# A change to a kernel

A Trainium2 kernel in raw Bass for eight cores. Each change is traced through the code before it is run; then its result is given, and at the end why.

## The inputs

From the reference program:

~~~python
D_MODEL = 1024
BATCH = 1
SEQ = 1024
DEPTH = 1
CHUNK = 64
MIX_WIDTH = D_MODEL
HG_HEADS = 4
HG_DK = 128
HG_DV = 128
HG_WIDTH = HG_HEADS * HG_DV
SW_HEADS = 8
SW_KV_HEADS = 2
SW_GROUP = SW_HEADS // SW_KV_HEADS
SW_HEAD_DIM = 64
SW_WIDTH = SW_HEADS * SW_HEAD_DIM
SW_WINDOW = 128
SW_WIN_CHUNKS = SW_WINDOW // CHUNK
IN_SIZES = (HG_HEADS * HG_DK, HG_HEADS * HG_DK, HG_WIDTH, HG_WIDTH,
            SW_WIDTH, SW_KV_HEADS * SW_HEAD_DIM, SW_KV_HEADS * SW_HEAD_DIM)
IN_OFFS = tuple(int(v) for v in np.cumsum((0,) + IN_SIZES))
IN_COLS = IN_OFFS[-1]
PEER_HEADS = 8
PEER_NKEYS = 128
PEER_NEXP = PEER_NKEYS * PEER_NKEYS
PEER_DKEY = 256
PEER_HALF = PEER_DKEY // 2
PEER_TOPK = 16
PEER_BLOCK = 128
RMS_EPS = 1e-6
kernel_name = "hymba_hgrn2_swa_peer_block"
_drawn_inputs = setup_inputs
def setup_inputs(seed: int = 0) -> dict:
    key = jax.random.key(seed)
    ks = jax.random.split(key, 13)
    f32 = jnp.float32
    nrm = lambda k, shp, sc: jax.random.normal(k, shp, f32) * sc
    return {
        "x": nrm(ks[0], (BATCH, SEQ, D_MODEL), 1.0),
        "norm1_g": 1.0 + nrm(ks[1], (DEPTH, D_MODEL), 0.02),
        "w_in": nrm(ks[2], (DEPTH, D_MODEL, IN_COLS), D_MODEL ** -0.5),
        "hg_lb_logits": nrm(ks[3], (DEPTH + 1, HG_HEADS * HG_DK), 1.0),
        "hg_norm_g": 1.0 + nrm(ks[4], (DEPTH, HG_WIDTH), 0.02),
        "sw_sinks": nrm(ks[5], (DEPTH, SW_HEADS), 0.5),
        "w_out": nrm(ks[6], (DEPTH, MIX_WIDTH, D_MODEL), MIX_WIDTH ** -0.5),
        "norm2_g": 1.0 + nrm(ks[7], (DEPTH, D_MODEL), 0.02),
        "peer_wq": nrm(ks[8], (DEPTH, D_MODEL, PEER_HEADS * PEER_DKEY), D_MODEL ** -0.5),
        "peer_subkeys": nrm(ks[9], (DEPTH, PEER_HEADS, 2, PEER_NKEYS, PEER_HALF), PEER_HALF ** -0.5),
        "peer_u": nrm(ks[10], (DEPTH, PEER_NEXP, D_MODEL), D_MODEL ** -0.5),
        "peer_v": nrm(ks[11], (DEPTH, PEER_NEXP, D_MODEL), PEER_HEADS ** -0.5),
        "final_norm_g": 1.0 + nrm(ks[12], (D_MODEL,), 0.02),
    }
def setup_inputs(seed=0):
    import zlib
    import numpy as np
    out = dict(_drawn_inputs(seed))
    spreads = {}
    factors = {'hg_norm_g': 9.397, 'sw_sinks': 24.164, 'final_norm_g': 24.101, 'norm2_g': 11.208}
    for name, (base, spread) in spreads.items():
        noise = np.random.default_rng([zlib.crc32(name.encode()), seed]).standard_normal(out[name].shape)
        drawn = base * np.exp(spread * noise) if base else spread * noise
        out[name] = __import__('jax').numpy.asarray(drawn.astype(out[name].dtype))
    for name, factor in factors.items():
        out[name] = (out[name] * factor).astype(out[name].dtype)
    return out
~~~

## The kernel

This version passes the check below. Parts that the changes do not touch are left out, as marked.

~~~python
from contextlib import ExitStack
import numpy as np
import concourse.bass as bass
from concourse import mybir
P = 128
F32 = mybir.dt.float32
U32 = mybir.dt.uint32
ALU = mybir.AluOpType
ACT = mybir.ActivationFunctionType
AX_X = mybir.AxisListType.X
NCORES = 8
D = 1024
SEQ = 1024
DC = D // P
HC = DC // 2
HG = 4
HW = HG * P
SW_HEADS, SW_KV, HD, T = 8, 2, 64, 64
GROUP = SW_HEADS // SW_KV
KV = 2 * SW_KV * HD
LEVELS = 6
PH, NKEYS, TOPK = 8, 128, 16
NHK = PH * TOPK
UNITS = PH // 2
EPS = 1e-6
LOG_FLOOR = 1e-18
ARG_CAP = 80.0
LN_SCALE = 2.0 ** -52
ROOT_START = float(0x5f3759df)
NEG = -3.0e38
SCRATCH = 4096
RING = 7
DIAGS = 8
ORDER = [3, 2, 1, 0, 7, 6, 5, 4]
XBUF = [0, 1, 1, 0, 1, 0, 2, 1]
BLOCKS = len(ORDER)
BATCHES = [slice(0, 1), slice(1, 2), slice(2, 4), slice(4, 8)]
QUARTER = [0, 1, 2, 3, 2, 3, 0, 1]
SMALL = 2 * DC + HG + GROUP + TOPK
PARTS = {"q": (0, HW), "z": (HW, HW), "i": (2 * HW, HW), "gate": (3 * HW, HW),
         "swq": (4 * HW, SW_HEADS * HD), "swkv": (4 * HW + SW_HEADS * HD, KV)}
def batch_of(column):
    return next(n for n, cols in enumerate(BATCHES) if column < cols.stop)
def is_own(n):
    return n % 4 == 0
def shape_constants():
# ... lines 47 to 57 left out
        to = u[:, None]
# ... lines 59 to 75 left out
    iota = np.tile(np.arange(TOPK, dtype=np.float32), (P, 1))
    shared = {"c_tables": np.concatenate([ident, pair, later], 1), "c_iota": iota,
              "c_levels": np.concatenate([sums.reshape(T, -1), level.reshape(T, -1)], 1)}
    return shared, np.stack([first, alibi]), np.stack([alibi, alibi])
class Steps:
    def __init__(self, eng, sem):
        self.eng, self.sem, self.n = eng, sem, 0
    def mark(self, ins):
        self.n += 1
        ins.then_inc(self.sem, 1)
        return self.n
    def until(self, n):
        self.eng.wait_ge(self.sem, n)
    def step(self, ins):
        self.until(self.mark(ins))
def row(ap, width):
    return ap.rearrange("(o n) -> o n", o=1).broadcast_to([P, width])
def inverse_root(nc, s, r, x, tmp):
    if r.shape[1] == 1:
        s.step(nc.vector.scalar_tensor_tensor(tmp, r, r, x, ALU.mult, ALU.mult))
    else:
        s.step(nc.vector.tensor_tensor(tmp, r, r, ALU.mult))
        s.step(nc.vector.tensor_tensor(tmp, tmp, x, ALU.mult))
    s.step(nc.vector.tensor_scalar(tmp, tmp, -0.5, 1.5, ALU.mult, ALU.add))
    s.step(nc.vector.tensor_tensor(r, r, tmp, ALU.mult))
def own_inverse_root(nc, s, r, x, tmp):
    bits, start = tmp.bitcast(U32), r.bitcast(U32)
    s.step(nc.vector.tensor_scalar(bits, x.bitcast(U32), 1, None, ALU.logical_shift_right))
    s.step(nc.vector.tensor_scalar(start, bits, -1.0, ROOT_START, ALU.mult, ALU.add))
    for _ in range(3):
        inverse_root(nc, s, r, x, tmp)
def build(nc, a):
    with ExitStack() as ctx:
        def sb(name, shape, dt=F32):
            return ctx.enter_context(nc.sbuf_tensor(name, shape, dt))
        def sem(name):
            return ctx.enter_context(nc.semaphore(name))
        ps = ctx.enter_context(nc.psum_tensor("ps", [P, 8, 512], F32))
# ... lines 114 to 117 left out
        tiny, unit, undo = sb("tiny", [P, 1]), sb("unit", [P, 1]), sb("undo", [P, 1])
        esink = sb("esink", [P, GROUP])
        stat, own_root = sb("stat", [P, 4, BLOCKS]), sb("own_root", [P, 2])
        lb2 = sb("lb2", [P, 2, HW])
        wzi = sb("wzi", [P, 2, DC, HW])
        pool_mem = sb("pool", [P, 3 * DC * HW + DC * KV])
        wout = sb("wout", [P, DC, D])
        wq_a_mem = sb("wq_a", [P, DC * HW])
        x_mem = sb("xblk", [P, 3 * DC * P + SMALL])
        x2 = [x_mem[:, n * DC * P:(n + 1) * DC * P].rearrange("p (c t) -> p c t", c=DC) for n in (2, 0, 1)]
        x_first, small = x_mem[:, 2 * DC * P:], x_mem[:, 3 * DC * P:]
        g1c, g2c, hgnc, sink, iota = (small[:, at:at + n] for at, n in ((0, DC), (DC, DC), (2 * DC, HG), (2 * DC + HG, GROUP), (2 * DC + HG + GROUP, TOPK)))
        ez, rz, ff, ffo, acc, kk, vp, vo, kd, kdo = (sb(n, [P, HW]) for n in ("ez", "rz", "ff", "ffo", "acc", "kk", "vp", "vo", "kd", "kdo"))
        dec, pick = sb("dec", [P, LEVELS + 1, T]), sb("pick", [P, LEVELS + 1, T])
        ke = pick[:, 0:LEVELS]
        attn = sb("attn", [P, HG, T])
        qT, kT, qb = sb("qT", [P, HG, T]), sb("kT", [P, HG, T]), sb("qb", [P, HG, T])
        state, btot = sb("state", [P, HG, P]), sb("btot", [P, HG])
        swq, kvn = sb("swq", [P, 2 * P]), sb("kvn", [P, 2, P])
        swT = sb("swT", [P, 4, P])
# ... lines 138 to 160 left out
        chunk = DC * HW
        def streamed(at, width):
            return pool_mem[:, at:at + DC * width].rearrange("p (c n) -> p c n", c=DC)
        w_q, w_gate, w_swq, w_swkv = streamed(0, HW), streamed(2 * chunk, HW), streamed(chunk, HW), streamed(3 * chunk, KV)
# ... lines 165 to 169 left out
        x_own = [x2[0], wq_a_mem[:, 0:DC * P].rearrange("p (c t) -> p c t", c=DC)]
        raw_parts = h2_a[:, 0:HW]
        natural = [wout[:, k, :] for k in range(BLOCKS)]
        pT = swT
# ... lines 174 to 179 left out
        def bank(n, k=1, parts=None):
            v = ps[:, n:n + k, :].rearrange("p a b -> p (a b)")
            return v if parts is None else v.rearrange("p (h t) -> p h t", h=parts)
        B_I, B_SUF, B_KDV, B_Q, B_S = 1, 2, 3, 6, 7
        B_PART, B_SWKV, B_QT, B_KT, B_TR, B_SC, B_PT, B_OT = (4, 6), (5, 1), (6, 5), (7, 5), (7, 2), (4, 2), (7, 3), (5, 3)
        B_D, B_LS, B_O, B_ON, B_Y, B_XT, B_H2, B_ACC = (6, 5), (4, 5), (7, 5), (6, 1), (5, 0), (4, 1), (2, 2), (4, 5)
        B_END, B_LB, B_DUP, B_BT = 0, 6, (5, 6), 6
        OWN = slice(T, P)
        def z_bank(n):
            return bank({1: 4, 6: B_Q}.get(n, 0))
        L = {n: sem(n) for n in ("x4_in wz0_in wz1_in wz2_in wz3_in wi0_in wi1_in wi2_in wi3_in lb_in q0_in q1_in gate0_in gate1_in swq_in swkv_in tables_in alibi_in "
                                 "wout_in xs_in gf_in out_sem").split()}
        x_in = [sem(f"x_in{n}") for n in range(BLOCKS)]
        nat_in = [sem(f"nat_in{n}") for n in range(BLOCKS)]
        wq_in, sk_in = ([sem(f"{name}{n}") for n in range(PH)] for name in ("wq_in", "sk_in"))
        uv_in = [sem(f"uv_in{n}") for n in range(RING)]
        S = {n: sem(n) for n in ("tab lbsm lbps lb xe dup dup_sb raw lexp ss ms rs ready xg xp z cap ex f logf suf esuf acc kd i vp stp part qg e_silu x_silu silu "
                                 "swkv kv_sb QT qT KT kT TR swT SC s p pn PT pT OT mixsw Dp E QK hs at kdv state bt bt_sb "
                                 "O osq oms ors on ON mixhg y x1 xsq xpr xms xrs xroot XT hT q_ps qn qT_ps qnT s_ps ss_sb "
                                 "H2 h2 sx gx rows gates dot diag vd fin").split()}
        act_steps, dve_steps = sem("act_steps"), sem("dve_steps")
        block = ctx.enter_context(nc.Block())
        @block.sync
        def _(sp):
            def load(to, src, done):
                sp.dma_start(to, src).then_inc(done, 16)
            def own_half_in(to, part, half):
                cs = slice(half * HC, (half + 1) * HC)
                load(to[:, cs], a["w_" + part][:, cs], L[f"{part}{half}_in"])
            def projection_in(k, part):
                for n in range(DC // 2):
                    cs = slice(2 * n, 2 * n + 2)
                    load(wzi[:, k, cs], a["w_" + part][:, cs], L[f"w{part}{n}_in"])
            def x_block(n):
                load(x2[XBUF[n]], a["xT"][ORDER[n]], x_in[n])
            def squares_input(k):
                load(natural[k], a["x"][ORDER[k]], nat_in[k])
            def queries_in(unit):
                load(wq_of[unit], a["w_query"][QUARTER[unit]], wq_in[unit])
            def keys_in(unit):
                load(skT[:, unit % 2], a["subkeysT"][:, 4 * QUARTER[unit]:4 * QUARTER[unit] + 4], sk_in[unit])
            load(x_first, a["x_first"], x_in[0])
            load(lb2[0:1].rearrange("p k n -> p (k n)"), a["hg_lb_logits"], L["lb_in"])
            projection_in(0, "z")
            squares_input(0)
            x_block(1)
            projection_in(1, "i")
            squares_input(1)
            load(tables[:].rearrange("p n t -> p (n t)"), a["c_tables"], L["tables_in"])
            load(levels[T:].rearrange("p n t -> p (n t)"), a["c_levels"], L["tables_in"])
            for half in range(2):
                own_half_in(w_q, "q", half)
                own_half_in(w_gate, "gate", half)
            load(x_own[1], a["xT"][ORDER[4]], L["x4_in"])
            load(w_swq, a["w_swq"], L["swq_in"])
            load(w_swkv, a["w_swkv"], L["swkv_in"])
# ... lines 236 to 240 left out
            load(st[:], a["alibi"][0], L["alibi_in"])
            sp.wait_ge(S["swkv"], 1)
            x_block(3)
            load(xs[0], a["x_own"][0], L["xs_in"])
# ... lines 245 to 247 left out
            keys_in(1)
            sp.wait_ge(S["part"], 2)
            for unit in range(3):
                queries_in(unit)
# ... lines 252 to 282 left out
        def _(pool):
            def scale_x(n):
                pool.wait_ge(x_in[n], 16)
                x = x2[XBUF[n]]
                nc.gpsimd.tensor_tensor(x, x, g1c.unsqueeze(2).broadcast_to([P, DC, P]), ALU.mult).then_inc(S["xp"], 1)
            def gather(s):
                if s >= RING:
                    pool.wait_ge(S["vd"], s - RING + 1)
                elif s == 0:
                    pool.wait_ge(S["q_ps"], 1)
                elif s == 2:
                    pool.wait_ge(S["q_ps"], 2)
                elif s == 4:
                    pool.wait_ge(S["swkv"], 2)
                at = lead_row[:] if s == 0 else rows[:, s // TOPK, s % TOPK:s % TOPK + 1]
                pool.indirect_dma_start(rings[s % RING], None, a["peer_uv"],
                                        bass.IndirectOffsetOnAxis(ap=at, axis=0)).then_inc(uv_in[s % RING], 16)
            pool.wait_ge(x_in[0], 16)
            scale_x(1)
            pool.wait_ge(L["x4_in"], 16)
            nc.gpsimd.tensor_tensor(x_own[1], x_own[1], g1c.unsqueeze(2).broadcast_to([P, DC, P]), ALU.mult).then_inc(S["xe"], 1)
            for n in range(2, 7):
                scale_x(n)
            for s in range(NHK):
                if s == 0:
                    pool.wait_ge(S["rows"], 1)
                elif s == 1:
                    pool.wait_ge(S["rows"], 2)
                elif s == TOPK // 2:
                    pool.wait_ge(S["rows"], 3)
                elif s % TOPK == 0:
                    pool.wait_ge(S["rows"], s // TOPK + 3)
                gather(s)
                if s == 18:
                    scale_x(7)
        @block.vector
        def _(dve):
            s = Steps(dve, dve_steps)
            v = nc.vector
            lb, neg_omlb = lb2[:, 0, :], lb2[:, 1, :]
            def scale_x(n):
                dve.wait_ge(x_in[n], 16)
                for half in range(2):
                    cs = slice(half * HC, (half + 1) * HC)
                    x = x2[XBUF[n]][:, cs]
                    v.tensor_tensor(x, x, g1c[:, cs].unsqueeze(2).broadcast_to([P, HC, P]), ALU.mult).then_inc(S["xg"], 1)
            def inverse_norms(b):
                cols = BATCHES[b]
                dve.wait_ge(S["ss"], cols.stop)
                s.step(v.tensor_scalar(stat[:, 1, cols], stat[:, 0, cols], 1.0 / D, EPS, ALU.mult, ALU.add))
                dve.sem_inc(S["ms"], 1)
                dve.wait_ge(S["rs"], b + 1)
                inverse_root(nc, s, stat[:, 2, cols], stat[:, 1, cols], stat[:, 3, cols])
                dve.sem_inc(S["ready"], 1)
            def cap(n):
                dve.wait_ge(S["z"], n + 1)
                v.tensor_scalar(ez[:], z_bank(n), stat[:, 2, n:n + 1], ARG_CAP, ALU.mult, ALU.min).then_inc(S["cap"], 1)
            def keys_and_forget(n):
                dve.wait_ge(S["ex"], n + 1)
                if n > 0 and is_own(n - 1):
                    dve.wait_ge(S["logf"], n)
                    dve.wait_ge(S["KT"], n // 4 + 1)
                elif n % 4 > 1:
                    dve.wait_ge(S["acc"], 2 * (n // 4) + n % 4 - 1)
# ... lines 347 to 352 left out
            def decayed_keys(n):
                dve.wait_ge(S["esuf"], n + 1)
                to = kdo if is_own(n) else kd
                v.tensor_tensor(to[:], to[:], kk[:], ALU.mult).then_inc(S["kd"], 1)
            def add_to_later(n):
                dve.wait_ge(S["logf"], n + 1)
                if n % 4 == 1:
                    v.tensor_tensor(acc[0:T], ff[0:T], ffo[0:T], ALU.add)
                    v.tensor_copy(acc[T:], ff[T:]).then_inc(S["acc"], 1)
                else:
                    dve.wait_ge(S["suf"], n + 1)
                    v.tensor_tensor(acc[:], acc[:], ff[:], ALU.add).then_inc(S["acc"], 1)
            def cap_silu(g):
                dve.wait_ge(S["qg"], g + 1)
                v.tensor_scalar(e_silu, qg[:], -ARG_CAP, -1.0, ALU.max, ALU.mult).then_inc(S["e_silu"], 1)
            def silu(g):
                dve.wait_ge(S["x_silu"], g + 1)
                s.step(v.scalar_tensor_tensor(e_silu, e_silu, 1.0, r_silu, ALU.add, ALU.mult))
                s.step(v.scalar_tensor_tensor(e_silu, e_silu, 2.0, r_silu, ALU.subtract, ALU.mult))
                v.scalar_tensor_tensor(qg[:], e_silu, -1.0, qg[:], ALU.mult, ALU.mult).then_inc(S["silu"], 1)
            def window_scores(g):
                dve.wait_ge(L["alibi_in"], 16 * (g + 1))
                dve.wait_ge(S["SC"], g + 1)
                scores = ps[:, B_SC[g]:B_SC[g] + 2, 0:2 * P].rearrange("p a (i t) -> p a i t", i=2)
                st4 = st[:].rearrange("p (a i) t -> p a i t", a=2)
# ... lines 378 to 382 left out
            def window_probs(g):
                dve.wait_ge(S["p"], g + 1)
                s.step(v.reduce_sum(ssum[:, 0, :], st[:], AX_X))
                s.step(v.tensor_tensor(ssum[:, 0, :], ssum[:, 0, :], esink[:], ALU.add))
                s.step(v.reciprocal(ssum[:, 1, :], ssum[:, 0, :]))
                v.tensor_tensor(st[:], st[:], ssum[:, 1, :].unsqueeze(2).broadcast_to([P, GROUP, P]), ALU.mult).then_inc(S["pn"], 1)
            def decayed(g, h):
                n = HG * g + h
                dve.wait_ge(S["E"], n + 1)
                if h == 0:
                    dve.wait_ge(S["qT"], g + 1)
                    dve.wait_ge(S["kT"], g + 1)
                if n > 0:
                    dve.wait_ge(S["at"], n)
                v.tensor_tensor(qb[:, h], qT[:, h], dec[:, LEVELS], ALU.mult)
                if g == 0:
                    v.tensor_copy(btot[:, h:h + 1], dec[:, LEVELS, T - 1:T])
                v.tensor_tensor(ke, dec[:, 0:LEVELS], kT[:, h].unsqueeze(1).broadcast_to([P, LEVELS, T]), ALU.mult)
                v.tensor_tensor(dec[:, 0:LEVELS], dec[:, 0:LEVELS], qT[:, h].unsqueeze(1).broadcast_to([P, LEVELS, T]), ALU.mult).then_inc(S["QK"], 1)
            def weights(g, h):
                n = HG * g + h
                dve.wait_ge(S["hs"], n + 1)
                scores = ps[OWN, B_LS[g], 0:(LEVELS + 1) * T].rearrange("p (n t) -> p n t", n=LEVELS + 1)
                s.step(v.tensor_tensor(pick[OWN], scores, level[OWN], ALU.mult))
                v.reduce_sum(attn[OWN, h, :], pick[OWN].rearrange("p n t -> p t n"), AX_X).then_inc(S["at"], 1)
# ... lines 408 to 418 left out
                v.tensor_tensor(st[OWN], st[OWN], ostat[OWN, 1, :].unsqueeze(2).broadcast_to([T, HG, P]), ALU.mult).then_inc(S["on"], 1)
            def mixed(g):
                dve.wait_ge(S["ON"], g + 1)
                v.tensor_tensor(mix_hg[:], bank(B_ON[g])[:, 0:HG * T].rearrange("p (h t) -> p h t", h=HG),
                                hgnc.unsqueeze(2).broadcast_to([P, HG, T]), ALU.mult).then_inc(S["mixhg"], 1)
            def first_x(g):
                dve.wait_ge(S["y"], g + 1)
                dve.wait_ge(L["xs_in"], 16 * (g + 1))
                v.tensor_tensor(xs[g], xs[g], bank(B_Y[g]), ALU.add).then_inc(S["x1"], 1)
# ... lines 428 to 457 left out
            def finish(g):
                inverse_norm(2 + g, B_END)
                if g == 0:
                    dve.wait_ge(L["gf_in"], 16)
                v.scalar_tensor_tensor(xs[g], bank(B_ACC[g]), xstat[:, 1, 2 + g:3 + g], gf, ALU.mult, ALU.mult).then_inc(S["fin"], 1)
            def first8(pair_of):
                return [s.mark(v.max(vals[:, 0:8], src)) for src, vals, _ in pair_of][-1]
            def drop8(pair_of, width):
                for n, (src, vals, idx) in enumerate(pair_of):
                    v.max_index(idx[:, 0:8], vals[:, 0:8], src)
                    done = s.mark(v.match_replace(rest[:, n, 0:width], vals[:, 0:8], src, NEG))
                s.until(done)
            def next8(pair_of, width):
                s.until([s.mark(v.max(vals[:, 8:16], rest[:, n, 0:width])) for n, (_, vals, _) in enumerate(pair_of)][-1])
            def find8(pair_of, width):
                s.until([s.mark(v.max_index(idx[:, 8:16], vals[:, 8:16], rest[:, n, 0:width]))
                         for n, (_, vals, idx) in enumerate(pair_of)][-1])
            def against_best(k):
                s.step(v.tensor_tensor(gates[:, k, :], best[:], best[:, 0:1].broadcast_to([P, TOPK]), ALU.subtract))
                dve.sem_inc(S["sx"], 1)
# ... lines 478 to 555 left out
            def slot(n):
                g = n // (NHK // 2)
                dve.wait_ge(uv_in[n % RING], 16 * (n // RING) + 16)
                if n % (NHK // 2) == 0:
                    dve.wait_ge(S["h2"], 2 * (g + 1))
                v.scalar_tensor_tensor(u[n % RING], u[n % RING], 1.0, h2[g], ALU.mult, ALU.mult,
                                       accum_out=dots[:, n:n + 1]).then_inc(S["dot"], 1)
            def chosen(k, lo, hi):
                for step in range(lo, hi):
                    choose(k, step)
            def slots(lo, hi):
                for n in range(lo, hi):
                    slot(n)
# ... lines 569 to 616 left out
            v.tensor_copy(state[:], bank(B_KDV, 1, HG)).then_inc(S["state"], 1)
# ... lines 618 to 760 left out
            def squares(k):
                act.wait_ge(nat_in[k], 16)
                f(natural[k], natural[k], ACT.Square, accum_out=stat[:, 0, k:k + 1]).then_inc(S["ss"], 1)
            def root(b):
                cols = BATCHES[b]
                act.wait_ge(S["ms"], b + 1)
                s.step(f(stat[:, 2, cols], stat[:, 1, cols], ACT.Ln))
                f(stat[:, 2, cols], stat[:, 2, cols], ACT.Exp, scale=-0.5).then_inc(S["rs"], 1)
            def exps(n):
                act.wait_ge(S["cap"], n + 1)
                s.step(f(ez[:], ez[:], ACT.Exp))
                s.step(f(rz[:], ez[:], ACT.Ln, bias=unit[:], scale=LN_SCALE))
                f(rz[:], rz[:], ACT.Exp, bias=undo[:], scale=-1.0).then_inc(S["ex"], 1)
            def log_forget(n):
                act.wait_ge(S["f"], n + 1)
                if is_own(n) and n > 0:
                    act.wait_ge(S["Dp"], HG)
                f((ffo if is_own(n) else ff)[:], ff[:], ACT.Ln, bias=tiny[:]).then_inc(S["logf"], 1)
            def decay_suffix(n):
                act.wait_ge(S["suf"], n + 1)
                if n % 4 > 1:
                    act.wait_ge(S["stp"], n)
                elif n == 4:
                    act.wait_ge(S["kdv"], 1)
                f((kdo if is_own(n) else kd)[:], bank(B_SUF), ACT.Exp).then_inc(S["esuf"], 1)
            def values(n):
                act.wait_ge(S["i"], n + 1)
                if n % 4 > 1:
                    act.wait_ge(S["stp"], n)
                elif n == 4:
                    act.wait_ge(S["kdv"], 1)
                act.wait_ge(S["ready"], batch_of(n) + 1)
                f((vo if is_own(n) else vp)[:], bank(B_I), ACT.Copy, scale=stat[:, 2, n:n + 1]).then_inc(S["vp"], 1)
            def own_roots(g):
                act.wait_ge(S["dup"], g + 1)
                copy(own_root[:, g:g + 1], bank(B_DUP[g])[:, 0:1]).then_inc(S["dup_sb"], 1)
            def second_parts():
                act.wait_ge(S["part"], 2)
                copy(raw_parts, bank(B_PART[1])).then_inc(S["raw"], 1)
            def lower_bounds():
                act.wait_ge(S["lbps"], 1)
                for k in range(2):
                    done = copy(lb2[:, k], bank(B_LB + k))
                done.then_inc(S["lb"], 1)
            def part_scaled(g):
                act.wait_ge(S["part"], g + 1)
                act.wait_ge(S["dup_sb"], g + 1)
                if g > 0:
                    act.wait_ge(S["on"], g)
                    act.wait_ge(S["raw"], 1)
                f(qg[:], raw_parts if g > 0 else bank(B_PART[g]), ACT.Copy, scale=own_root[:, g:g + 1]).then_inc(S["qg"], 1)
            def exps_silu(g):
                act.wait_ge(S["e_silu"], g + 1)
                s.step(f(e_silu, e_silu, ACT.Exp))
                s.step(f(r_silu, e_silu, ACT.Ln, bias=unit[:], scale=LN_SCALE))
                f(r_silu, r_silu, ACT.Exp, bias=undo[:], scale=-1.0).then_inc(S["x_silu"], 1)
            def window_scaled(g):
                act.wait_ge(S["swkv"], g + 1)
                act.wait_ge(S["dup_sb"], g + 1)
                if g > 0:
                    act.wait_ge(S["y"], g)
                to = bank(B_SWKV[g])
                f(swq[:], to[:, 0:KV], ACT.Copy, scale=own_root[:, g:g + 1])
                f(kvn[:].rearrange("p n d -> p (n d)"), to[:, KV:2 * KV], ACT.Copy, scale=stat[:, 2, 4 * g:4 * g + 1]).then_inc(S["kv_sb"], 1)
            def queries_turned(g):
                act.wait_ge(S["QT"], g + 1)
                copy(qT[:], bank(B_QT[g])[:, 0:HG * T].rearrange("p (h t) -> p h t", h=HG)).then_inc(S["qT"], 1)
            def keys_turned(g):
                act.wait_ge(S["KT"], g + 1)
                copy(kT[:], bank(B_KT[g])[:, 0:HG * T].rearrange("p (h t) -> p h t", h=HG)).then_inc(S["kT"], 1)
            def window_turned(g):
                act.wait_ge(S["TR"], g + 1)
                act.wait_ge(S["silu"], g + 1)
                copy(swT[:], bank(B_TR[g], 1, 4)).then_inc(S["swT"], 1)
            def window_exps(g):
                act.wait_ge(S["s"], g + 1)
                f(esink[:], esink[:], ACT.Exp)
                f(st[:], st[:], ACT.Exp).then_inc(S["p"], 1)
            def probs_turned(g):
                act.wait_ge(S["PT"], g + 1)
                copy(pT[:], bank(B_PT[g], 1, GROUP)).then_inc(S["pT"], 1)
            def window_mixed(g):
                act.wait_ge(S["OT"], g + 1)
                if g > 0:
                    act.wait_ge(S["y"], g)
                copy(mix_sw, bank(B_OT[g])[:, 0:HG * T].rearrange("p (h t) -> p h t", h=HG)).then_inc(S["mixsw"], 1)
            def level_decays(g, h):
                n = HG * g + h
                act.wait_ge(S["Dp"], n + 1)
                if n > 0:
                    act.wait_ge(S["hs"], n)
                f(dec[:].rearrange("p n t -> p (n t)"), bank(B_D[g])[:, 0:(LEVELS + 1) * T], ACT.Exp).then_inc(S["E"], 1)
            def output_squares(g):
                act.wait_ge(S["O"], g + 1)
                for h in range(HG):
                    f(st[OWN, h], bank(B_O[g], 1, HG)[OWN, h, :], ACT.Square, accum_out=ostat[OWN, 0, h:h + 1]).then_inc(S["osq"], 1)
            def output_root():
                act.wait_ge(S["oms"], 1)
                s.step(f(ostat[OWN, 1, :], ostat[OWN, 0, :], ACT.Ln))
                f(ostat[OWN, 1, :], ostat[OWN, 1, :], ACT.Exp, scale=-0.5).then_inc(S["ors"], 1)
            def x_squares(k):
                if k < 2:
                    act.wait_ge(S["x1"], k + 1)
                else:
                    act.wait_ge(S["vd"], NHK // 2 * (k - 1))
                junk = raw_parts if k == 0 else st[:].rearrange("p i t -> p (i t)")
                f(junk, xs[k] if k < 2 else bank(B_ACC[k - 2]), ACT.Square, accum_out=sumsq[:, k:k + 1]).then_inc(S["xsq"], 1)
            def x_root(k):
                act.wait_ge(S["xms"], k + 1)
                s.step(f(xstat[:, 1, k:k + 1], xstat[:, 0, k:k + 1], ACT.Ln))
                f(xstat[:, 1, k:k + 1], xstat[:, 1, k:k + 1], ACT.Exp, scale=-0.5).then_inc(S["xrs"], 1)
            def peer_queries(k):
                act.wait_ge(S["q_ps"], k + 1)
                if k > 0:
                    act.wait_ge(S["qT_ps"], k)
                copy(qn[:].rearrange("p n d -> p (n d)"), bank(B_Q)[:, 0:2 * P]).then_inc(S["qn"], 1)
            def peer_turned(k):
                act.wait_ge(S["qT_ps"], k + 1)
                if k > 0:
                    act.wait_ge(S["s_ps"], k)
                copy(qnT[:].rearrange("p n d -> p (n d)"), bank(B_Q)[:, 2 * P:4 * P]).then_inc(S["qnT"], 1)
            def peer_scores(k):
                act.wait_ge(S["s_ps"], k + 1)
                act.wait_ge(S["xroot"], k // UNITS + 1)
                if k > 1:
                    act.wait_ge(S["sx"], k - 1)
                f(ss[:, k % 2].rearrange("p n d -> p (n d)"), bank(B_S)[:, 0:2 * P], ACT.Copy,
                  scale=xstat[:, 1, k // UNITS:k // UNITS + 1]).then_inc(S["ss_sb"], 1)
            def normed_rows(g):
                act.wait_ge(S["H2"], g + 1)
                act.wait_ge(S["xroot"], g + 1)
                for half in range(2):
                    f(h2[g][:, half * HW:(half + 1) * HW], bank(B_H2[g] + half), ACT.Copy, scale=xstat[:, 1, g:g + 1]).then_inc(S["h2"], 1)
            def gate_exps(k):
                act.wait_ge(S["sx"], k + 1)
                f(gates[:, k, :], gates[:, k, :], ACT.Exp).then_inc(S["gx"], 1)
# ... lines 897 to 906 left out
            def second_half_out(g):
                act.wait_ge(S["fin"], g + 1)
                act.dma_start(a["out"][g * T:(g + 1) * T, HW:D], xs[g][T:, :]).then_inc(L["out_sem"], 16)
            def exps_and_logs():
                nc.scalar.preload_act_table_set("natural_log_exp_and_others")
            def slots(lo, hi):
                for n in range(lo, hi):
                    slot(n)
            def total_decays():
                act.wait_ge(S["bt"], 1)
                act.wait_ge(S["state"], 2)
                f(btot[:], bank(B_BT)[:, 0:HG], ACT.Exp).then_inc(S["bt_sb"], 1)
# ... lines 919 to 1076 left out
            slots(105, NHK)
            exps_and_logs()
            x_squares(3)
            x_root(3)
            second_half_out(1)
        @block.tensor
        def _(pe):
            mm, tr = nc.tensor.matmul, nc.tensor.transpose
            def x_ready(n):
                if n == 0:
                    pe.wait_ge(S["xg"], 2)
                else:
                    pe.wait_ge(S["xp"], n)
            def forgets(n, lo=0, hi=DC):
                if lo == 0:
                    x_ready(n)
                    if n == 6:
                        pe.wait_ge(S["qnT"], 3)
                    elif n > 1:
                        pe.wait_ge(S["cap"], min(n, 6))
                for c in range(lo, hi):
                    if n == 0 and c % 2 == 0:
                        pe.wait_ge(L[f"wz{c // 2}_in"], 16)
                    done = mm(z_bank(n), x2[XBUF[n]][:, c, :], wzi[:, 0, c, :], start=(c == 0), stop=(c == DC - 1))
                if hi == DC:
                    done.then_inc(S["z"], 1)
            def values(n, lo=0, hi=DC):
                if lo == 0:
                    if n > 0:
                        pe.wait_ge(S["vp"], n)
                    if n == 4:
                        pe.wait_ge(S["kv_sb"], 2)
                for c in range(lo, hi):
                    if n == 0 and c % 2 == 0:
                        pe.wait_ge(L[f"wi{c // 2}_in"], 16)
                    done = mm(bank(B_I), x2[XBUF[n]][:, c, :], wzi[:, 1, c, :], start=(c == 0), stop=(c == DC - 1))
                if hi == DC:
                    done.then_inc(S["i"], 1)
            def suffix(n):
                pe.wait_ge(S["logf"], n + 1)
                if n % 4 > 0:
                    pe.wait_ge(S["esuf"], n)
                if is_own(n):
                    if n > 0:
                        pe.wait_ge(S["s"], 2)
                    for half in range(2):
                        hs = slice(half * T, (half + 1) * T)
                        done = mm(bank(B_SUF)[hs], later[hs, hs], ffo[hs], start=True, stop=True)
                else:
                    mm(bank(B_SUF), later[:], ff[:], start=True, stop=False)
                    if n % 4 == 1:
                        done = mm(bank(B_SUF), ones[0:T, :], ffo[0:T, :], start=False, stop=True)
                    else:
                        pe.wait_ge(S["acc"], 2 * (n // 4) + n % 4 - 1)
                        done = mm(bank(B_SUF), ones[:], acc[:], start=False, stop=True)
                done.then_inc(S["suf"], 1)
            def state_step(n):
                pe.wait_ge(S["kd"], n + 1)
                pe.wait_ge(S["vp"], n + 1)
                if n == 4:
                    pe.wait_ge(S["state"], 2)
                    pe.wait_ge(S["mixsw"], 2)
                keys, vals, rows_of = (kdo, vo, slice(0, T)) if is_own(n) else (kd, vp, slice(0, P))
                for h in range(HG):
                    hs = slice(h * P, (h + 1) * P)
                    done = mm(bank(B_KDV, 1, HG)[:, h, :], keys[rows_of, hs], vals[rows_of, hs], start=(n % 4 == 0 and h == 0), stop=(n % 4 == 3 and h == HG - 1))
                done.then_inc(S["stp"], 1)
            def own_state():
                pe.wait_ge(S["state"], 1)
                for h in range(HG):
                    hs = slice(h * P, (h + 1) * P)
                    done = mm(bank(B_KDV, 1, HG)[:, h, :], kdo[OWN, hs], vo[OWN, hs], start=True, stop=True)
                done.then_inc(S["kdv"], 1)
            def total_decays():
                pe.wait_ge(S["acc"], 5)
                pe.wait_ge(S["qnT"], UNITS)
                for h in range(HG):
                    done = mm(bank(B_BT)[:, h:h + 1], acc[:, h * P:(h + 1) * P], ones[:, 0:1], start=True, stop=True)
                done.then_inc(S["bt"], 1)
            def keys_turned(g):
                pe.wait_ge(S["f"], 4 * g + 1)
                if g == 0:
                    pe.wait_ge(L["tables_in"], 32)
                else:
                    pe.wait_ge(S["qT"], 2)
                for h in range(HG):
                    done = tr(bank(B_KT[g])[:, h * T:(h + 1) * T], kk[OWN, h * P:(h + 1) * P], ident[OWN, OWN])
                done.then_inc(S["KT"], 1)
            def queries_turned(g):
                pe.wait_ge(S["silu"], g + 1)
                if g > 0:
                    pe.wait_ge(S["xms"], 1)
                else:
                    pe.wait_ge(S["raw"], 1)
                for h in range(HG):
                    done = tr(bank(B_QT[g])[:, h * T:(h + 1) * T], qg[0:T, h * P:(h + 1) * P], ident[0:T, 0:T])
                done.then_inc(S["QT"], 1)
            def queries_and_gate(g, lo=0, hi=DC):
                if g == 0:
                    pe.wait_ge(S["cap"], 2)
# ... lines 1177 to 1179 left out
                for c in range(lo, hi):
                    if g == 0 and c % HC == 0:
                        pe.wait_ge(L[f"q{c // HC}_in"], 16)
                        pe.wait_ge(L[f"gate{c // HC}_in"], 16)
                    mm(bank(B_PART[g])[0:T], own[:, c, :], w_q[:, c, :], start=(c == 0), stop=(c == DC - 1))
                    done = mm(bank(B_PART[g])[OWN], own[:, c, :], w_gate[:, c, :], start=(c == 0), stop=(c == DC - 1))
                if hi == DC:
                    done.then_inc(S["part"], 1)
            def window_projected(g):
                if g == 0:
                    pe.wait_ge(L["swq_in"], 16)
                    pe.wait_ge(L["swkv_in"], 16)
                    pe.wait_ge(S["dup_sb"], 1)
                else:
                    pe.wait_ge(S["vp"], 4)
                x = x2[XBUF[4 * g]]
                to = bank(B_SWKV[g])
                for c in range(DC):
                    for kv in range(SW_KV):
                        mm(to[kv * T:(kv + 1) * T, 0:KV], x[:, c, T:], w_swq[:, c, kv * KV:(kv + 1) * KV], start=(c == 0), stop=(c == DC - 1))
                for c in range(DC):
                    done = mm(to[:, KV:2 * KV], x[:, c, :], w_swkv[:, c, :], start=(c == 0), stop=(c == DC - 1))
                done.then_inc(S["swkv"], 1)
            def window_turned(g):
                pe.wait_ge(S["kv_sb"], g + 1)
                if g == 0:
                    pe.wait_ge(S["kT"], 1)
                else:
                    pe.wait_ge(S["h2"], 2)
# ... lines 1209 to 1212 left out
                mm(to[0:T, 3, :], kvn[:, 0, T:], ident[:], start=True, stop=True)
                mm(to[T:, 3, :], kvn[:, 0, 0:T], ident[:], start=True, stop=True).then_inc(S["TR"], 1)
            def window_scores(g):
                pe.wait_ge(S["swT"], g + 1)
                if g == 0:
                    pe.wait_ge(S["qg"], 1)
                else:
                    pe.wait_ge(S["state"], 2)
                for n in range(2):
                    for odd in range(2):
                        rows_of = slice(odd * T, (odd + 1) * T)
                        for kv in range(SW_KV):
                            ts = slice(kv * T, (kv + 1) * T)
                            done = mm(ps[ts, B_SC[g] + odd, n * P:(n + 1) * P], swT[rows_of, n, ts], swT[rows_of, 2 + (kv ^ odd), :],
                                      start=True, stop=True)
                done.then_inc(S["SC"], 1)
            def probs_turned(g):
                pe.wait_ge(S["pn"], g + 1)
                for i in range(GROUP):
                    done = tr(bank(B_PT[g], 1, GROUP)[:, i, :], st[:, i, :], ident[:])
                done.then_inc(S["PT"], 1)
            def window_outputs(g):
                pe.wait_ge(S["pT"], g + 1)
                for i in range(GROUP):
                    odd, n = divmod(i, 2)
                    for kv in range(SW_KV):
                        at = (kv * 2 + n) * T
                        done = mm(ps[odd * T:(odd + 1) * T, B_OT[g], at:at + T], kvn[:, 1, kv * HD:(kv + 1) * HD],
                                  pT[:, i, kv * T:(kv + 1) * T], start=True, stop=True)
                done.then_inc(S["OT"], 1)
            def level_sums(g, h):
                n = HG * g + h
                if h == 0:
                    pe.wait_ge(S["logf"], 4 * g + 1)
                    pe.wait_ge(S["qT"], g + 1)
                    pe.wait_ge(S["kT"], g + 1)
                else:
                    pe.wait_ge(S["E"], n)
                    if g > 0:
                        pe.wait_ge(S["at"], n)
                mm(bank(B_D[g])[:, 0:(LEVELS + 1) * T], ffo[OWN, h * P:(h + 1) * P], sums[OWN], start=True, stop=True).then_inc(S["Dp"], 1)
            def level_scores(g, h):
                n = HG * g + h
                pe.wait_ge(S["QK"], n + 1)
                if h > 0:
                    pe.wait_ge(S["at"], n)
                elif g == 0:
                    pe.wait_ge(S["s"], 1)
                for m in range(LEVELS):
                    mm(ps[OWN, B_LS[g], m * T:(m + 1) * T], ke[:, m, :], dec[:, m, :], start=True, stop=True)
                mm(ps[OWN, B_LS[g], LEVELS * T:(LEVELS + 1) * T], kT[:, h, :], qT[:, h, :], start=True, stop=True).then_inc(S["hs"], 1)
            def outputs_inside(g):
                pe.wait_ge(S["at"], HG * (g + 1))
                if g == 0:
                    pe.wait_ge(S["pT"], 1)
                else:
                    pe.wait_ge(S["state"], 3)
                for h in range(HG):
                    mm(bank(B_O[g])[OWN, h * P:(h + 1) * P], attn[OWN, h, :], vo[OWN, h * P:(h + 1) * P], start=(h == 0), stop=False)
            def outputs_from_state(g):
                pe.wait_ge(S["state"], 1 + 2 * g)
                for h in range(HG):
                    done = mm(bank(B_O[g])[OWN, h * P:(h + 1) * P], qb[:, h, :], state[:, h, :], start=False, stop=(h == HG - 1))
                done.then_inc(S["O"], 1)
# ... lines 1277 to 1299 left out
            def turned_x(g):
                pe.wait_ge(S["x1"], g + 1)
                pe.wait_ge(S["at"], HG * (g + 1))
                for c in range(HC):
                    done = tr(bank(B_XT[g], 1, HC)[:, c, :], xs[g][:, c * P:(c + 1) * P], ident[:])
                done.then_inc(S["XT"], 1)
            def halves_summed(k, where):
                pe.wait_ge(S["xsq"], k + 1)
                mm(bank(where)[:, 0:1], pair[:], sumsq[:, k:k + 1], start=True, stop=True).then_inc(S["xpr"], 1)
# ... lines 1309 to 1326 left out
            def peer_turned(k):
                pe.wait_ge(S["qn"], k + 1)
                for n in range(2):
                    done = tr(bank(B_Q)[:, (2 + n) * P:(3 + n) * P], qn[:, n, :], ident[:])
                done.then_inc(S["qT_ps"], 1)
# ... lines 1332 to 1341 left out
            def normed_rows(g):
                pe.wait_ge(S["state"], 2 + g)
                pe.wait_ge(S["esuf"], 4 * (g + 1))
                for half in range(2):
# ... lines 1346 to 1350 left out
            def slot(n):
                g, m = divmod(n, NHK // 2)
                pe.wait_ge(S["diag"], n + 1)
                for half in range(2):
                    done = mm(bank(B_ACC[g])[half * T:(half + 1) * T], diag[:, n % DIAGS], vr[n % RING][:, half * HW:(half + 1) * HW],
                              start=(m == 0), stop=(m == NHK // 2 - 1))
                done.then_inc(S["vd"], 1)
            def slots(lo, hi):
                for n in range(lo, hi):
                    slot(n)
            def joined_x(g):
                pe.wait_ge(S["x1"], g + 1)
                for half in range(2):
                    hs = slice(half * T, (half + 1) * T)
                    mm(bank(B_ACC[g])[hs], ident[:, hs], xs[g], start=False, stop=False)
            def lower_bounds():
                pe.wait_ge(S["tab"], 1)
                pe.wait_ge(S["lbsm"], 1)
                for k in range(2):
                    done = mm(bank(B_LB + k), ones[0:1, :], lb2[0:1, k], start=True, stop=True)
                done.then_inc(S["lbps"], 1)
            def own_roots(g):
                pe.wait_ge(L["tables_in"], 32)
                pe.wait_ge(S["ready"], len(BATCHES) if g > 0 else 1)
                if g > 0:
                    pe.wait_ge(S["E"], HG)
                mm(bank(B_DUP[g])[:, 0:1], pair[OWN], stat[OWN, 2, 4 * g:4 * g + 1], start=True, stop=True).then_inc(S["dup"], 1)
            forgets(0, 0, 6)
            lower_bounds()
            forgets(0, 6, DC)
            values(0)
            forgets(1)
            values(1, 0, HC)
            keys_turned(0)
            suffix(0)
            own_roots(0)
            values(1, HC, DC)
            queries_and_gate(0)
            state_step(0)
# ... lines 1390 to 1397 left out
            window_scores(0)
            forgets(3)
            level_scores(0, 0)
            level_sums(0, 1)
            suffix(2)
            probs_turned(0)
            values(2)
            level_scores(0, 1)
            level_sums(0, 2)
            suffix(3)
            window_outputs(0)
            state_step(2)
            values(3, 0, HC)
            level_scores(0, 2)
            level_sums(0, 3)
            mixed_out(0, 1, mix_sw)
            values(3, HC, DC)
            own_roots(1)
            level_scores(0, 3)
            state_step(3)
            outputs_inside(0)
            outputs_from_state(0)
# ... lines 1420 to 1582 left out
def lay_out(inputs):
    def arr(n):
        return np.ascontiguousarray(inputs[n])
    def parts_first(w):
        return np.ascontiguousarray(w.reshape(DC, P, -1).transpose(1, 0, 2))
    def by_halves(v):
        return np.ascontiguousarray(v.reshape(-1, T, 2, HW).transpose(0, 2, 1, 3).reshape(-1, P, HW))
    shared, first, alibi = shape_constants()
    w_in, wq = arr("w_in")[0], arr("peer_wq")[0]
    for n, (at, width) in PARTS.items():
# ... lines 1593 to 1596 left out
    small = [arr(g)[0].reshape(DC, P).T for g in ("norm1_g", "norm2_g")] + [arr("hg_norm_g")[0].reshape(HG, P).T]
# ... lines 1598 to 1600 left out
    shared["gf"] = by_halves(np.broadcast_to(arr("final_norm_g"), (T, D)))[0]
    shared["peer_uv"] = np.concatenate([arr("peer_u")[0], arr("peer_v")[0]], 1)
    x = arr("x")[0]
    padded = np.concatenate([np.zeros(((NCORES - 1) * T, D), x.dtype), x], 0)
    maps = []
    for c in range(NCORES):
        mine = np.ascontiguousarray(padded[c * T:c * T + BLOCKS * P].reshape(BLOCKS, P, D))
        own = np.stack([mine[3, T:], mine[7, T:]])
        turned = np.ascontiguousarray(mine.reshape(BLOCKS, P, DC, P).transpose(0, 3, 2, 1))
        maps.append({**shared, "x": mine, "xT": turned, "x_first": np.concatenate([turned[ORDER[0]].reshape(P, -1)] + small, 1), "x_own": by_halves(own),
                     "alibi": first if c == 0 else alibi})
    return maps
def kernel(**inputs):
    import concourse.bacc as bacc
    from concourse.bass_utils import run_bass_kernel_spmd
    nc = bacc.Bacc("TRN2", target_bir_lowering=False, num_devices=1, dynamic_dma_scratch_size=SCRATCH)
    maps = lay_out(inputs)
    a = {name: nc.dram_tensor(name, v.shape, mybir.dt.from_np(v.dtype), kind="ExternalInput").ap()
         for name, v in maps[0].items()}
    a["out"] = nc.dram_tensor("out", (P, D), F32, kind="ExternalOutput").ap()
    build(nc, a)
    result = run_bass_kernel_spmd(nc, maps, core_ids=list(range(NCORES)))
    both = np.stack([result.results[c]["out"].reshape(2, T, D) for c in range(NCORES)], 1)
    return both.reshape(1, SEQ, D)
~~~

## The check

Each version is built for the chip and then run in the instruction-level simulator with its race detector on. The run must end, and the outputs must be finite and agree with the reference within bounds. A version can fail by a data race, a semaphore race, a deadlock, NaN or inf, wrong values, a read of memory that it has not written, or a refusal by the build. The simulator fills memory that was never written with NaN and refuses most reads of bytes that still belong to an earlier tile.

## Change 1, to the kernel above

~~~diff
--- before.py
+++ after.py
@@ -124,8 +124,9 @@
         wout = sb("wout", [P, DC, D])
         wq_a_mem = sb("wq_a", [P, DC * HW])
         x_mem = sb("xblk", [P, 3 * DC * P + SMALL])
-        x2 = [x_mem[:, n * DC * P:(n + 1) * DC * P].rearrange("p (c t) -> p c t", c=DC) for n in (2, 0, 1)]
-        x_first, small = x_mem[:, 2 * DC * P:], x_mem[:, 3 * DC * P:]
+        x2 = [x_mem[:, n * DC * P:(n + 1) * DC * P].rearrange("p (c t) -> p c t", c=DC) for n in range(2)]
+        small, x_first = x_mem[:, 2 * DC * P:2 * DC * P + SMALL], x_mem[:, 2 * DC * P:]
+        x2.insert(0, x_mem[:, 2 * DC * P + SMALL:].rearrange("p (c t) -> p c t", c=DC))
         g1c, g2c, hgnc, sink, iota = (small[:, at:at + n] for at, n in ((0, DC), (DC, DC), (2 * DC, HG), (2 * DC + HG, GROUP), (2 * DC + HG + GROUP, TOPK)))
         ez, rz, ff, ffo, acc, kk, vp, vo, kd, kdo = (sb(n, [P, HW]) for n in ("ez", "rz", "ff", "ffo", "acc", "kk", "vp", "vo", "kd", "kdo"))
         dec, pick = sb("dec", [P, LEVELS + 1, T]), sb("pick", [P, LEVELS + 1, T])
@@ -194,7 +195,7 @@
         wq_in, sk_in = ([sem(f"{name}{n}") for n in range(PH)] for name in ("wq_in", "sk_in"))
         uv_in = [sem(f"uv_in{n}") for n in range(RING)]
         S = {n: sem(n) for n in ("tab lbsm lbps lb xe dup dup_sb raw lexp ss ms rs ready xg xp z cap ex f logf suf esuf acc kd i vp stp part qg e_silu x_silu silu "
-                                 "swkv kv_sb QT qT KT kT TR swT SC s p pn PT pT OT mixsw Dp E QK hs at kdv state bt bt_sb "
+                                 "swq swkv kv_sb QT qT KT kT TR swT SC s p pn PT pT OT mixsw Dp E QK hs at kdv state bt bt_sb "
                                  "O osq oms ors on ON mixhg y x1 xsq xpr xms xrs xroot XT hT q_ps qn qT_ps qnT s_ps ss_sb "
                                  "H2 h2 sx gx rows gates dot diag vd fin").split()}
         act_steps, dve_steps = sem("act_steps"), sem("dve_steps")
@@ -206,8 +207,8 @@
             def own_half_in(to, part, half):
                 cs = slice(half * HC, (half + 1) * HC)
                 load(to[:, cs], a["w_" + part][:, cs], L[f"{part}{half}_in"])
-            def projection_in(k, part):
-                for n in range(DC // 2):
+            def projection_in(k, part, lo=0, hi=DC // 2):
+                for n in range(lo, hi):
                     cs = slice(2 * n, 2 * n + 2)
                     load(wzi[:, k, cs], a["w_" + part][:, cs], L[f"w{part}{n}_in"])
             def x_block(n):
@@ -218,12 +219,16 @@
                 load(wq_of[unit], a["w_query"][QUARTER[unit]], wq_in[unit])
             def keys_in(unit):
                 load(skT[:, unit % 2], a["subkeysT"][:, 4 * QUARTER[unit]:4 * QUARTER[unit] + 4], sk_in[unit])
-            load(x_first, a["x_first"], x_in[0])
+            half = SMALL + HC * P
+            load(x_first[:, 0:half], a["x_first"][:, 0:half], x_in[0])
             load(lb2[0:1].rearrange("p k n -> p (k n)"), a["hg_lb_logits"], L["lb_in"])
-            projection_in(0, "z")
+            projection_in(0, "z", 0, 1)
+            load(x_first[:, half:], a["x_first"][:, half:], x_in[0])
+            projection_in(0, "z", 1)
             squares_input(0)
+            projection_in(1, "i", 0, 2)
             x_block(1)
-            projection_in(1, "i")
+            projection_in(1, "i", 2)
             squares_input(1)
             load(tables[:].rearrange("p n t -> p (n t)"), a["c_tables"], L["tables_in"])
             load(levels[T:].rearrange("p n t -> p (n t)"), a["c_levels"], L["tables_in"])
@@ -293,6 +298,8 @@
                 elif s == 2:
                     pool.wait_ge(S["q_ps"], 2)
                 elif s == 4:
+                    pool.wait_ge(S["swq"], 2)
+                elif s == 6:
                     pool.wait_ge(S["swkv"], 2)
                 at = lead_row[:] if s == 0 else rows[:, s // TOPK, s % TOPK:s % TOPK + 1]
                 pool.indirect_dma_start(rings[s % RING], None, a["peer_uv"],
@@ -321,8 +328,8 @@
             v = nc.vector
             lb, neg_omlb = lb2[:, 0, :], lb2[:, 1, :]
             def scale_x(n):
-                dve.wait_ge(x_in[n], 16)
                 for half in range(2):
+                    dve.wait_ge(x_in[n], 16 * (half + 1))
                     cs = slice(half * HC, (half + 1) * HC)
                     x = x2[XBUF[n]][:, cs]
                     v.tensor_tensor(x, x, g1c[:, cs].unsqueeze(2).broadcast_to([P, HC, P]), ALU.mult).then_inc(S["xg"], 1)
@@ -1083,9 +1090,7 @@
         def _(pe):
             mm, tr = nc.tensor.matmul, nc.tensor.transpose
             def x_ready(n):
-                if n == 0:
-                    pe.wait_ge(S["xg"], 2)
-                else:
+                if n > 0:
                     pe.wait_ge(S["xp"], n)
             def forgets(n, lo=0, hi=DC):
                 if lo == 0:
@@ -1095,6 +1100,8 @@
                     elif n > 1:
                         pe.wait_ge(S["cap"], min(n, 6))
                 for c in range(lo, hi):
+                    if n == 0 and c % HC == 0:
+                        pe.wait_ge(S["xg"], c // HC + 1)
                     if n == 0 and c % 2 == 0:
                         pe.wait_ge(L[f"wz{c // 2}_in"], 16)
                     done = mm(z_bank(n), x2[XBUF[n]][:, c, :], wzi[:, 0, c, :], start=(c == 0), stop=(c == DC - 1))
@@ -1196,7 +1203,8 @@
                 to = bank(B_SWKV[g])
                 for c in range(DC):
                     for kv in range(SW_KV):
-                        mm(to[kv * T:(kv + 1) * T, 0:KV], x[:, c, T:], w_swq[:, c, kv * KV:(kv + 1) * KV], start=(c == 0), stop=(c == DC - 1))
+                        done = mm(to[kv * T:(kv + 1) * T, 0:KV], x[:, c, T:], w_swq[:, c, kv * KV:(kv + 1) * KV], start=(c == 0), stop=(c == DC - 1))
+                done.then_inc(S["swq"], 1)
                 for c in range(DC):
                     done = mm(to[:, KV:2 * KV], x[:, c, :], w_swkv[:, c, :], start=(c == 0), stop=(c == DC - 1))
                 done.then_inc(S["swkv"], 1)
@@ -1375,9 +1383,8 @@
                 if g > 0:
                     pe.wait_ge(S["E"], HG)
                 mm(bank(B_DUP[g])[:, 0:1], pair[OWN], stat[OWN, 2, 4 * g:4 * g + 1], start=True, stop=True).then_inc(S["dup"], 1)
-            forgets(0, 0, 6)
+            forgets(0)
             lower_bounds()
-            forgets(0, 6, DC)
             values(0)
             forgets(1)
             values(1, 0, HC)
@@ -1404,9 +1411,9 @@
             values(2)
             level_scores(0, 1)
             level_sums(0, 2)
-            suffix(3)
             window_outputs(0)
             state_step(2)
+            suffix(3)
             values(3, 0, HC)
             level_scores(0, 2)
             level_sums(0, 3)
@@ -1607,7 +1614,7 @@
         mine = np.ascontiguousarray(padded[c * T:c * T + BLOCKS * P].reshape(BLOCKS, P, D))
         own = np.stack([mine[3, T:], mine[7, T:]])
         turned = np.ascontiguousarray(mine.reshape(BLOCKS, P, DC, P).transpose(0, 3, 2, 1))
-        maps.append({**shared, "x": mine, "xT": turned, "x_first": np.concatenate([turned[ORDER[0]].reshape(P, -1)] + small, 1), "x_own": by_halves(own),
+        maps.append({**shared, "x": mine, "xT": turned, "x_first": np.concatenate(small + [turned[ORDER[0]].reshape(P, -1)], 1), "x_own": by_halves(own),
                      "alibi": first if c == 0 else alibi})
     return maps
 def kernel(**inputs):
~~~

### Trace

1. The hunks in diff order:
   - x_mem: `small` moves to the front of the third region. `x_first` still starts at 2*DC*P. x2[0] now starts at 2*DC*P+SMALL.
   - A semaphore `swq` is added to S.
   - `projection_in` gains `lo` and `hi`.
   - SP splits the load of `x_first` in two, both onto x_in[0], and interleaves them with the z weight loads; `x_block(1)` moves between the i weight loads.
   - Pool `gather`: s == 4 waits for swq 2, and s == 6 waits for swkv 2.
   - DVE `scale_x` waits for x_in[n] at 16 and then at 32.
   - PE `x_ready(0)` waits for nothing. `forgets(0)` waits for xg 1 at c = 0 and xg 2 at c = 4.
   - PE `window_projected` increments swq after its query matmuls.
   - PE runs all of `forgets(0)` before `lower_bounds()`, and `suffix(3)` after `state_step(2)`.
   - Host: `x_first` is concatenated with `small` first.

2. Layout. DC*P = 1024 and SMALL = 16+4+4+16 = 40. x_mem has 3*1024+40 = 3112 columns. `small` is columns 2048 to 2088 and x2[0] is 2088 to 3112, which is 1024 columns and rearranges as 8 by 128. The comprehension gives columns 0 and 1024, and `insert(0, ...)` puts the third region first. The old list was regions 2, 0, 1, so x2[1] and x2[2] keep their places. The host array has width 40+1024 = 1064, equal to the width of `x_first`, with the 40 first. The layouts agree and no space is added. Other pieces of `small` are built on lines left out, but only their order relative to x changed.

3. Split size. `half = SMALL + HC * P` = 40+512 = 552. The first transfer covers `small` and chunks c = 0 to 3. The second covers columns 552 to 1064, chunks 4 to 7. The two destinations are disjoint and together complete. DVE half 0 reads chunks 0 to 3 and g1c, all in the first transfer. Half 1 reads chunks 4 to 7, in the second. The coverage is right provided each wait proves its own transfer.

4. Does each wait prove that? The SP order is: first `x_first` piece, `.then_inc(done, 16)` on x_in[0]; the load of `lb2`; one z weight load; then the second `x_first` piece, again 16 on x_in[0]. No `wait_ge` stands between them, so SP can issue the second while the first is in flight. The final value is 32.
   - DVE half 0 runs `dve.wait_ge(x_in[n], 16)`.
   - Pool runs `pool.wait_ge(x_in[0], 16)` before multiplying by g1c.

   The Trainium skill, in its DMA page, says a DMA raises its semaphore through engines that finish independently, that two DMAs in flight sharing a semaphore can let an intermediate threshold pass early, and that issue order on a queue is not completion order. By hand: 15 increments from the first piece and 1 from the second also make 16, while one share of chunks 0 to 3 and of g1c is missing. Both pieces span 128 partitions, so k is 16 on each. The strong write ordering holds only within one SDMA engine, so one engine may be done with both pieces while another has not finished the first.

5. Could another wait close this for DVE or Pool? Before half 0, DVE's `scale_x` has only the wait for 16. The call site of `scale_x(0)` is on lines left out, so whether a wait stands there cannot be told. On the printed Pool stream, `wait_ge(x_in[0], 16)` is the first instruction and `scale_x(1)` adds only x_in[1]. Nothing there comes before the wait for 16 itself. The threshold 16 can be met by different increments, so this suspicion is a fault.

6. Do the other shared semaphores have the same shape? `tables_in` takes two loads and is waited for at 32 in the printed PE waits, the full count, so any mixture is harmless. `uv_in[n % RING]` is waited for per round, and the next gather on that slot waits for `S["vd"]` at s-RING+1, a value that follows use of the previous arrival. Neither resembles x_in[0], where 16 is an intermediate value with both loads outstanding.

7. xg and `forgets(0)`. DVE increments xg after each half, reaching 2. PE waits for 1 at c = 0 and 2 at c = 4, since c // HC + 1 = 1 and 2. Chunk 3 belongs to half 0 and chunk 4 to half 1. `values(0)` comes later on the same PE queue, after xg 2. These counts match.

8. Moving `lower_bounds()` behind `forgets(0, 6, DC)`: can it cycle? The earlier `forgets(0, 0, 6)` already waited for xg 2, so both scalings had to come before lbps. The newly earlier waits are only wz3_in, an unconditional load. It writes bank 6 and 7, while z_bank(0) is bank 0. No cycle.

9. `suffix(3)` after `state_step(2)`. `suffix(3)` waits for logf 4, esuf 3 and acc 2. `state_step(2)` waits for kd 3 and vp 3. ACT's `decay_suffix(3)` waits for suf 4 and also stp 3; since stp 3 already required `window_outputs(0)`, pT must precede it on ACT. Any DVE wait for suf 4 must not stand before `decayed_keys(2)`, and that call order is left out. The printed waits form no cycle. Bank 2 is not touched by `window_outputs(0)` (bank 5) or `state_step(2)` (bank 3).

10. swq. In `window_projected`, `done` is the last query matmul (c = 7, kv = 1) when swq is incremented, and it is reassigned by the kv loop. The counts reach 1 and 2 for g = 0 and 1. The Trainium skill says matmuls complete in program order, so swq 2 covers all reads of `w_swq`. The rings mapping to pool memory is left out; whether slots 4 and 5 lie only on `w_swq` cannot be told. The pool is 14336 columns, seven slots of 2048, with `w_swkv` exactly one slot, which fits slot 6 alone. A semaphore sharing the name of the buffer `swq` follows `acc` and `kd`, which are both buffer and semaphore names here.

11. Weighing. Layout, xg counts and PE order are consistent in the printed lines, with the ring mapping and the DVE call order unseen. The certain defect is x_in[0]: two unordered DMAs of 16 each, with waits at 16 on DVE and Pool. It is met at the very start of the run, before anything else altered. Its natural report is a wait that different increments can meet; read as memory it would be a race on chunks 0 to 3 and g1c, which ranks second. The forecast is a semaphore race.

Verdict before the run: it fails with a semaphore race (chance of passing: 10 in 100).

### Result

The version failed with a semaphore race.

~~~text
SemaphoreRace: Pool (I-130) waits for semaphore $122 x_in0 >= 16, which can be met by SP (I-52) (incremented it to 16) and also by SP (I-55) (incremented it to 32): on hardware the wait may pass after either.
~~~

## Trying a fix

Step 4 found this fault: I-52 and I-55 are the two pieces of `x_first`, and Pool's I-130 waits for x_in0 at 16. The second piece needs another semaphore; `wz2_in` serves, with both its waits raised to the full 32, since chunk 4 needs both loads.

~~~diff
--- before.py
+++ after.py
@@ -224,5 +224,5 @@
             load(lb2[0:1].rearrange("p k n -> p (k n)"), a["hg_lb_logits"], L["lb_in"])
             projection_in(0, "z", 0, 1)
-            load(x_first[:, half:], a["x_first"][:, half:], x_in[0])
+            load(x_first[:, half:], a["x_first"][:, half:], L["wz2_in"])
             projection_in(0, "z", 1)
             squares_input(0)
@@ -330,5 +330,5 @@
             def scale_x(n):
                 for half in range(2):
-                    dve.wait_ge(x_in[n], 16 * (half + 1))
+                    dve.wait_ge(L["wz2_in"] if half else x_in[n], 32 if half else 16)
                     cs = slice(half * HC, (half + 1) * HC)
                     x = x2[XBUF[n]][:, cs]
@@ -1104,5 +1104,5 @@
                         pe.wait_ge(S["xg"], c // HC + 1)
                     if n == 0 and c % 2 == 0:
-                        pe.wait_ge(L[f"wz{c // 2}_in"], 16)
+                        pe.wait_ge(L[f"wz{c // 2}_in"], 32 if c == HC else 16)
                     done = mm(z_bank(n), x2[XBUF[n]][:, c, :], wzi[:, 0, c, :], start=(c == 0), stop=(c == DC - 1))
                 if hi == DC:
~~~

x_in[0] now ends at 16 from one load, and `wz2_in` is waited for only at its total of 32, by DVE half 1 and by PE at c = 4. Both loads are unconditional, so no cycle arises, and no semaphore or space is added. DVE likely scales only block 0. The main risk is a fault hidden so far: the ring slots behind swq, or the moved `suffix(3)` against the unseen DVE order. Chance of passing: 77 in 100.

The patched version passed the check.

The run confirms that the split loads, swq waits and PE order pass once x_in0 counts one piece; it was not run on a chip. The patch cures the race but over-orders: DVE's second half now also waits for the z weights of chunks 4 and 5, giving up that overlap. "both its waits raised" is false: `wz2_in` had one wait, PE's, raised from 16; DVE's was moved from x_in0, already at 32. "DVE likely scales only block 0" rests on left-out calls.

## Why change 1 failed

The rule that decides the case is in the message and in the Trainium skill's DMA page: the engines finish independently, so a count shared by two DMAs in flight can reach a threshold on increments from the later one. Before the change one load fed `x_in[0]`, so 16 meant that everything had landed. DVE's first-half wait had the same defect as Pool's; the message does not name it.

A chip can be harmed. The count of 16 may arrive while part of the first piece is missing, so DVE could scale stale chunks or use a stale `g1c`. That was not run.

The trace in hindsight. The forecast was right. Step 4 decided it, and step 5 found no wait on Pool ahead of the one for 16.

Step 9's clause "since stp 3 already required `window_outputs(0)`" holds, but only by queue order. `state_step(2)` itself waits for kd 3 and vp 3; `window_outputs(0)` stands before it on the PE queue and waits for pT 1.

The patched version keeps the new PE order and the swq waits, which settles for the checker the doubts left by left-out lines in step 9 (DVE call order) and step 10 (ring mapping).

To carry over. When one load is split into two that can be in flight together, check every wait on their semaphore, on all engines: a wait for the first 16 proves neither piece. Wait for the full total of both pieces, or issue the second only after a wait for the first. To use the first piece while the second is in flight, count the second on another semaphore; if that one is shared with a further load in flight, wait for its full total.
